# A change to a kernel

A Trainium2 kernel in Tile. Each change is traced through the code before it is run; then its result is given, and at the end why.

## The inputs

From the reference program:

~~~python
D_MODEL = 1024
BATCH = 1
SEQ = 256
DEPTH = 2
D_FF = 2816
NORM_EPS = 1e-6
NSA_HEADS = 8
NSA_KV_HEADS = 2
NSA_GROUP = NSA_HEADS // NSA_KV_HEADS
NSA_HEAD_DIM = 64
CMP_BLOCK = 32
CMP_STRIDE = 16
SEL_BLOCK = 64
SEL_TOPK = 16
WINDOW = 512
Q_BLOCK = 128
ROPE_THETA = 10000.0
FORCE_SCORE = 1e4
SSD_HEADS = 16
SSD_HEAD_DIM = 64
SSD_D_INNER = SSD_HEADS * SSD_HEAD_DIM
SSD_GROUPS = 2
SSD_STATE = 128
SSD_CONV = 4
SSD_CHUNK = 128
SSD_NORM_EPS = 1e-5
RWKV_HEAD_DIM = 64
RWKV_HEADS = D_MODEL // RWKV_HEAD_DIM
DECAY_LORA = 64
AAA_LORA = 64
GATE_LORA = 160
RWKV_GN_EPS = 64e-5
N_EVEN = (DEPTH + 1) // 2
N_ODD = DEPTH // 2
NSA_Q_W = NSA_HEADS * NSA_HEAD_DIM
NSA_KV_W = NSA_KV_HEADS * NSA_HEAD_DIM
SSD_XBC = SSD_D_INNER + 2 * SSD_GROUPS * SSD_STATE
IN_SPLITS = (NSA_Q_W, NSA_KV_W, NSA_KV_W, NSA_KV_W, NSA_KV_W, NSA_KV_W, NSA_KV_W,
             NSA_HEADS * 3, SSD_D_INNER, SSD_XBC, SSD_HEADS)
IN_WIDTH = sum(IN_SPLITS)
MIX_OUT_WIDTH = NSA_Q_W + SSD_D_INNER
def setup_inputs(seed=0):
    out = dict(first_inputs(seed))
    for name, value in second_inputs(seed + 1).items():
        if name != "x":
            out[name + "_2"] = value
    return out
def setup_inputs(seed=0):
    import zlib
    import numpy as np
    out = dict(_drawn_inputs(seed))
    spreads = {}
    factors = {'a_cmp_pe_k': 8.0,
     'a_cmp_pe_v': 8.0,
     'c_w1': 8.0,
     'c_w2': 8.0,
     'c_ln_b': 3.984,
     'norm_g_2': 6.185,
     'lam_q2_2': 8.0,
     'subln_g_2': 8.0,
     'final_g_2': 2.672}
    for name, (base, spread) in spreads.items():
        noise = np.random.default_rng([zlib.crc32(name.encode()), seed]).standard_normal(out[name].shape)
        drawn = base * np.exp(spread * noise) if base else spread * noise
        out[name] = __import__('jax').numpy.asarray(drawn.astype(out[name].dtype))
    for name, factor in factors.items():
        out[name] = (out[name] * factor).astype(out[name].dtype)
    return out
~~~

## The kernel

This version passes the check below. Parts that the changes do not touch are left out, as marked.

~~~python
import itertools
import math
from contextlib import ExitStack
import numpy as np
import concourse.bass as bass
import concourse.tile as tile
from concourse import mybir
F32 = mybir.dt.float32
FR = mybir.dt.float32r
BF = mybir.dt.bfloat16
I32 = mybir.dt.int32
AF = mybir.ActivationFunctionType
OP = mybir.AluOpType
AX = mybir.AxisListType.X
PSUM = bass.MemoryType.PSUM
T = 256
D = 1024
TM = T + 16
F = 2816
KT = D // 128
FT = F // 128
EPS = 1e-6
def _tables():
# ... lines 24 to 33 left out
    for t in range(2):
        c[f"rope{t}"] = np.concatenate([co[t] / 8, si[t] / 8, co[t], si[t]], 1)
# ... lines 36 to 54 left out
    ang2 = (np.arange(TM, dtype=f)[None, :] * inv2[:, None]).astype(f).astype(np.float64)
# ... lines 56 to 70 left out
SHARED = {"qr0", "qr1", "kr0", "kr1", "ropeA", "ropeB", "P", "PT", "R", "E", "yt", "xds", "xd", "state", "ecs", "sq", "zs", "vbd", "yh", "yl"}
UW, NRAW, NHL = 1024, 3, 4
# ... lines 73 to 76 left out
class Net:
# ... lines 78 to 130 left out
    def psum(self, tag="at", bufs=4):
        return self.ps.tile([128, 512], F32, name=self.nm(tag), tag=tag, bufs=bufs)
# ... lines 133 to 136 left out
    def weight(self, src, kt, cols, srcs=None, gain=None):
# ... lines 138 to 140 left out
        for dst, s in srcs(r) if srcs else [(r, src)]:
            nc.sync.dma_start(dst, s)
# ... lines 143 to 145 left out
    def split(self, r, kt, cols, gain=None):
        nc = self.nc
        hi = self.slot("whi", FR, NHL, self.nloc[1])
        lo = self.slot("wlo", FR, NHL, self.nloc[1])
        self.unit += 1
        h = hi[:, : kt * cols].rearrange("p (k c) -> p k c", k=kt)
        l = lo[:, : kt * cols].rearrange("p (k c) -> p k c", k=kt)
        if gain is None:
            nc.scalar.activation(h, r, AF.Copy)
            nc.vector.tensor_tensor(l, r, h, OP.subtract)
        else:
            nc.scalar.activation(h, r, AF.Copy, scale=gain)
            nc.vector.scalar_tensor_tensor(l, r, gain, h, op0=OP.mult, op1=OP.subtract)
        return h, l
    def mm3(self, out, xh, xl, wh, wl, start, stop, w_stationary=False):
        mm = self.nc.tensor.matmul
# ... lines 162 to 170 left out
        V_ = self.nc.vector
# ... lines 172 to 179 left out
        V_.scalar_tensor_tensor(p, p, 2.961082696914673, y, op0=OP.add, op1=OP.mult)
        V_.scalar_tensor_tensor(y, q, 0.9603146314620972, p, op0=OP.add, op1=OP.mult)
        return y
    def rsqrt(self, v, n, tag="rs"):
# ... lines 184 to 232 left out
    def xT(self, t, layer, i, norm=False):
# ... lines 234 to 238 left out
        def evac(k, p):
            g = self.gain(layer, i, k)
            nc.scalar.activation(self.xh[:, k, c], p, AF.Copy, scale=g)
            nc.vector.scalar_tensor_tensor(self.xl[:, k, c], p, g, self.xh[:, k, c], op0=OP.mult, op1=OP.subtract)
# ... lines 243 to 267 left out
    def ffn(self, layer, which, nxt, mid=None):
# ... lines 269 to 273 left out
        with tc.tile_pool(name=self.nm("ffn"), bufs=1) as fp:
# ... lines 275 to 277 left out
            for c in range(6):
# ... lines 279 to 307 left out
                for t in range(2):
# ... lines 309 to 317 left out
                    nc.vector.tensor_tensor(htl[c][:, :, tk], pv, hth[c][:, :, tk], OP.subtract)
# ... lines 319 to 390 left out
    def rope_tok(self, pool, out, src, t, off, dims):
        nc = self.nc
        tab = self.c(f"rope{t}")
# ... lines 394 to 400 left out
        A = pool.tile([128, 512], F32, name=self.nm("ropeA"), tag="t2k", bufs=N2K)
# ... lines 402 to 404 left out
        Av = A[:, :tot * 64].rearrange(f"p ({nd} e) -> p {nd} e", e=64, **kw)
# ... lines 406 to 408 left out
        cb = cb.to_broadcast([128, *dims, 32])
        sb = sb.to_broadcast([128, *dims, 32])
# ... lines 411 to 415 left out
        nc.vector.tensor_tensor(out[..., 0:32], Av[..., 0:32], Bv[..., 0:32], OP.subtract)
# ... lines 417 to 419 left out
    def mixer0(self, nxt):
        nc, a, tc = self.nc, self.a, self.tc
        mm = nc.tensor.matmul
# ... lines 423 to 426 left out
        def tile_(shape, tag, dt=F32, bufs=1):
            if tag in SHARED:
                tag, bufs = "t2k", N2K
            return mp.tile(shape, dt, name=self.nm(tag), tag=tag, bufs=bufs)
# ... lines 431 to 459 left out
        qT = tile_([128, 4, T], "qT")
        kbd = tile_([128, 2, 2, T], "kbd")
        nc.gpsimd.memset(kbd, 0.0)
# ... lines 463 to 475 left out
        for t in range(2):
# ... lines 477 to 479 left out
            self.keys(p, kbd, 0, t)
# ... lines 481 to 489 left out
        for t in range(2):
# ... lines 491 to 494 left out
            nc.vector.tensor_copy(qT[:, :, tk], p.rearrange("p (j c) -> p j c", j=4))
# ... lines 496 to 500 left out
        for t in range(2):
            p = self.tr_psum()
            nc.tensor.transpose(p[:, 256:384], kr[t][:, 2].rearrange("p v e -> p (v e)"), self.ident)
            self.keys(p, kbd, 1, t)
# ... lines 505 to 517 left out
        def attention():
            prep = self.ssd_decays(mp, dtr, pb[:, 1, :], S)
            for _ in self.nsa(mp, kcb, vbd, qT, kbd, V, gates, oTh, oTl, S):
# ... lines 521 to 528 left out
        for ct in range(8, 12, 2):
# ... lines 530 to 540 left out
        one = self.c("le")[:, 127:128]
# ... lines 542 to 544 left out
        def gated(t):
# ... lines 546 to 558 left out
            rs = self.rsqrt(v, 2, "gn")
            rb = self.tr_psum()
            for g in range(2):
                dg = tile_([128, 128], "dg", bufs=2)
                nc.vector.tensor_scalar(dg, self.ident, rs[:, g:g + 1], None, op0=OP.mult)
                mm(rb[:, g * 128:(g + 1) * 128], ones, dg, start=True, stop=True)
            for g in range(2):
                y = xc[:, g * 4:g * 4 + 4, tk]
                nc.vector.tensor_tensor(y, y, rb[:, None, g * 128:(g + 1) * 128].to_broadcast([128, 4, 128]), OP.mult)
                h, l = tile_([128, 4, 128], "yh", FR), tile_([128, 4, 128], "yl", FR)
                nc.scalar.activation(h, y, AF.Copy)
                nc.vector.tensor_tensor(l, y, h, OP.subtract)
# ... lines 571 to 594 left out
    def keys(self, p, kbd, i, t):
        for v in range(2):
            r = slice(v * 64, (v + 1) * 64)
            self.nc.scalar.copy(kbd[r, i, v, t * 128:(t + 1) * 128], p[r, 128 * (i + 1):128 * (i + 2)])
    def compress(self, mp, lhs, w2):
        nc, a = self.nc, self.a
        mm = nc.tensor.matmul
        def tile_(shape, tag, dt=F32, bufs=1):
            return mp.tile(shape, dt, name=self.nm(tag), tag=tag, bufs=bufs)
# ... lines 604 to 606 left out
        for i, n in enumerate("kv"):
# ... lines 608 to 623 left out
            else:
# ... lines 625 to 628 left out
                nc.vector.tensor_tensor(vbd, p[:, None, 256:320].to_broadcast([128, 8, 64]), self.c("vmask")[:, :, None].to_broadcast([128, 8, 64]), OP.mult)
        return kcb, vbd
    def nsa(self, mp, kcb, vbd, qT, kbd, V, gates, oTh, oTl, S):
        nc, a, tc = self.nc, self.a, self.tc
        mm = nc.tensor.matmul
        def tile_(shape, tag, dt=F32, bufs=1):
            if tag in SHARED:
                tag, bufs = "t2k", N2K
            return mp.tile(shape, dt, name=self.nm(tag), tag=tag, bufs=bufs)
# ... lines 638 to 644 left out
        for t in range(2):
            for j in range(4):
                mm(scp[:, t * 128 + j * 32:t * 128 + (j + 1) * 32], qT[:, j, t * 128:(t + 1) * 128], kcb, start=True, stop=True)
        pcT = []
        for t in range(2):
            s = tile_([128, 8, 16], "pc", bufs=2)
            cn = self.c(f"cneg{t}")[:, None, :].to_broadcast([128, 8, 16])
            ck = self.c(f"cok{t}")[:, None, :].to_broadcast([128, 8, 16])
            nc.vector.tensor_tensor(s, scp[:, t * 128:(t + 1) * 128].rearrange("p (h c) -> p h c", h=8), cn, OP.add)
            m = self.small(8, "cm")
            nc.vector.tensor_reduce(m, s, AX, OP.max)
            nc.vector.tensor_tensor(s, s, m[:, :, None].to_broadcast([128, 8, 16]), OP.subtract)
            nc.scalar.activation(s, s, AF.Exp)
            nc.vector.tensor_tensor(s, s, ck, OP.mult)
            nc.vector.tensor_reduce(m, s, AX, OP.add)
# ... lines 660 to 662 left out
            nc.vector.tensor_tensor(s, s, m[:, :, None].to_broadcast([128, 8, 16]), OP.mult)
# ... lines 664 to 669 left out
        for t in range(2):
# ... lines 671 to 673 left out
            for br in range(2):
                P = []
# ... lines 676 to 679 left out
                for u in range(8 // hpb):
                    bank = self.psum()
                    bv = bank.rearrange("p (h k) -> p h k", h=hpb)
                    mm(bv, idr, negr[:, None, 256 - W:256].to_broadcast([128, hpb, W]), start=True, stop=False)
                    for jj in range(hpb // 2):
                        j = u * (hpb // 2) + jj
                        mm(bv[:, 2 * jj:2 * jj + 2, :], qT[:, j, tk], kbd[:, br, :, 0:W], start=False, stop=jj == hpb // 2 - 1)
                    hs = slice(u * hpb, (u + 1) * hpb)
                    nc.vector.tensor_reduce(mx[:, hs], bv, AX, OP.max)
                    nc.vector.tensor_scalar(mx[:, hs], mx[:, hs], -1.0, None, op0=OP.mult)
                    pt = tile_([128, hpb, W], "P", bufs=5)
# ... lines 691 to 702 left out
                    P.append(pt)
                    S["last"] = pt[:, hpb - 1, 0:1]
                    yield
                for kb in range(nk):
                    PT = []
                    for v in range(2):
                        p = self.tr_psum()
                        for j in range(4):
                            pt = P[(2 * j) // hpb]
# ... lines 712 to 724 left out
            nc.vector.tensor_tensor(oTl[:, :, tk], ov, oTh[:, :, tk], OP.subtract)
# ... lines 726 to 746 left out
    def ssd_decays(self, mp, dtr, a_log, S):
        nc = self.nc
        mm = nc.tensor.matmul
        def tile_(shape, tag, dt=F32, bufs=1):
            if tag in SHARED:
                tag, bufs = "t2k", N2K
            return mp.tile(shape, dt, name=self.nm(tag), tag=tag, bufs=bufs)
# ... lines 754 to 759 left out
        nc.vector.scalar_tensor_tensor(dA, dtv, -1.0, ndt[:, None, :].to_broadcast([128, 2, 16]), op0=OP.mult, op1=OP.mult)
        gt, le = self.c("gt"), self.c("le")
        S["ds"] = tile_([128, 16], "ds")
        yield
        for c in range(2):
            for q in range(4):
                h0 = q * 4
                R = tile_([128, 4, 128], "R", bufs=2)
                nc.vector.tensor_tensor(R, dA[:, c, h0:h0 + 4, None].to_broadcast([128, 4, 128]), le[:, None, :].to_broadcast([128, 4, 128]), OP.mult)
# ... lines 769 to 772 left out
                if c == 0:
                    nc.vector.tensor_copy(S["ds"][:, h0:h0 + 4], E[:, :, 127])
                yield
        for g in range(2):
            S["ecs", g] = ecs = tile_([128, 4, 128], "ecs")
            bank = self.psum()
            for i in range(4):
                hp = g * 4 + i
                dbl = tile_([128, 2, 64], "dbl", bufs=2)
                nc.vector.tensor_copy(dbl, dA[:, 1, 2 * hp:2 * hp + 2, None].to_broadcast([128, 2, 64]))
# ... lines 783 to 785 left out
    def ssd(self, mp, xc, dsk, S, c):
        nc = self.nc
        mm = nc.tensor.matmul
        def tile_(shape, tag, dt=F32, bufs=1):
            if tag in SHARED:
                tag, bufs = "t2k", N2K
            return mp.tile(shape, dt, name=self.nm(tag), tag=tag, bufs=bufs)
# ... lines 793 to 798 left out
        nc.vector.tensor_tensor(cbm, p[:, 0:256].rearrange("p (g l) -> p g l", g=2), le[:, None, :].to_broadcast([128, 2, 128]), OP.mult)
        xd = []
        for g in range(2):
# ... lines 802 to 805 left out
            nc.vector.tensor_tensor(xd[g], p.rearrange("p (h e) -> p h e", h=8), S["dt"][:, c, g * 8:(g + 1) * 8, None].to_broadcast([128, 8, 64]), OP.mult)
# ... lines 807 to 813 left out
        for g in range(2):
            yd = self.psum()
            for q in range(2):
                E = S["E", c, g * 2 + q]
                nc.vector.tensor_tensor(E, E, cbm[:, g:g + 1, :].to_broadcast([128, 4, 128]), OP.mult)
# ... lines 819 to 835 left out
            if c == 0:
                xs = tile_([128, 8, 64], "xds")
                nc.vector.tensor_tensor(xs, xd[g], S["ds"][:, g * 8:(g + 1) * 8, None].to_broadcast([128, 8, 64]), OP.mult)
# ... lines 839 to 860 left out
    def m1_low(self, k0, k1):
        V_, n = self.nc.vector, k1 - k0
        r, m = (self.wp.tile([128, UW], F32, name=self.nm("lraw"), tag="raw", bufs=NRAW)[:, 0:n * 288].rearrange("p (k c) -> p k c", k=n) for _ in range(2))
        for c0, c1, i, w in ((0, 64, 1, "c_w1"), (64, 128, 4, "c_a1"), (128, 288, 5, "c_g1")):
            self.nc.sync.dma_start(r[:, :, c0:c1], self.a[w][0].rearrange("(k p) c -> p k c", p=128)[:, k0:k1, :])
            V_.tensor_tensor(m[:, :, c0:c1], r[:, :, c0:c1], self.par[:, i * 8 + k0:i * 8 + k1, None].to_broadcast([128, n, c1 - c0]), OP.mult)
        V_.tensor_tensor(r, r, m, OP.subtract)
# ... lines 868 to 877 left out
    def mixer1(self, nxt):
        nc, a, tc = self.nc, self.a, self.tc
        mm = nc.tensor.matmul
        V_, S_ = nc.vector, nc.scalar
# ... lines 882 to 884 left out
        def tile_(shape, tag, dt=F32, bufs=1):
            return mp.tile(shape, dt, name=self.nm(tag), tag=tag, bufs=bufs)
# ... lines 887 to 905 left out
        V_.tensor_copy(blk.rearrange("p (h e) -> p h e", h=2), hsel[:, :, None].to_broadcast([128, 2, 64]))
# ... lines 907 to 915 left out
        for t in range(2):
            if t:
                hi, lo = (s4([128, KT, 129], n, FR) for n in ("hi", "lo"))
            else:
                hi, lo = hl[0][:, 0], hl[0][:, 1]
            for k0 in (0, 4):
                ks = slice(k0, k0 + 4)
                src = hp[:, ks, t * 128:t * 128 + 129]
                S_.activation(hi[:, ks], src, AF.Copy)
                V_.tensor_tensor(lo[:, ks], src, hi[:, ks], OP.subtract)
            bank = self.psum_p()
            for k in range(KT):
                for i in range(2):
                    c = slice(1 - i, 129 - i)
                    self.mm3(bank[:, 0:288], hi[:, k, c], lo[:, k, c], lw[k][i][0], lw[k][i][1], k + i == 0, k == KT - 1 and i == 1)
# ... lines 931 to 936 left out
        for ks in (slice(0, 4), slice(4, 8)):
            V_.tensor_tensor(xx[:, ks, :], hp[:, ks, 0:256], hp[:, ks, 1:257], OP.subtract)
# ... lines 939 to 945 left out
        def mix(i):
            out = []
            def steps():
                for q in range(2):
                    hi, lo = s4([128, 4, T], "mh", FR), s4([128, 4, T], "ml", FR)
                    out.append((hi, lo))
                    for c in range(2):
# ... lines 953 to 957 left out
                        S_.activation(hi[:, cs], f, AF.Copy)
                        V_.tensor_tensor(lo[:, cs], f, hi[:, cs], OP.subtract)
# ... lines 960 to 974 left out
        at = [s4([128, 4, T], "at") for _ in range(2)]
# ... lines 976 to 1014 left out
        def selection():
            x = s2([8, 512], "sel")
            V_.tensor_copy(x.rearrange("p (h e) -> p h e", h=8), self.ident[0:8, 0:8, None].to_broadcast([8, 8, 64]))
            return x
        def padded(src):
            out = []
            for pr in range(2):
                rs = slice(pr * 64, pr * 64 + 64)
                out.append(s4([128, 4, T], "pad"))
                nc.gpsimd.memset(out[pr][64 - pr * 64:128 - pr * 64], 0.0)
                S_.copy(out[pr][rs], src[rs])
# ... lines 1026 to 1030 left out
        def keys(hf):
# ... lines 1032 to 1055 left out
            for t in range(2):
                tk = slice(t * 128, (t + 1) * 128)
                for pr in range(2):
                    bank = self.psum()
                    for c in range(4):
                        mm(bank[:, c * 128:(c + 1) * 128], at[hf][:, c, tk], Ap[hf][pr][:, c, tk], start=True, stop=True)
                    bv = bank.rearrange("p (c t) -> p c t", c=4)
                    u0 = hf * 8 + pr * 4
# ... lines 1064 to 1077 left out
        def inverses():
# ... lines 1079 to 1082 left out
            for t in range(31, 0, -1):
                w = 32 - t
                tv = tmp[:, 0:t * w].rearrange("p (s w) -> p s w", s=t)
                V_.tensor_tensor(tv, EL[:, 0:t, t:t + 1].to_broadcast([128, t, w]), XE[:, t:t + 1, t:32].to_broadcast([128, t, w]), OP.mult)
# ... lines 1087 to 1102 left out
        def ui(t, h):
            hf, c, pr = h // 8, (h % 8) // 2, h % 2
            return hf * 8 + pr * 4 + c
        def pairs(t, hf, L, R, m, out, bank_of=None):
            tk = slice(t * 128, (t + 1) * 128)
            for pr in range(2):
                bank = (bank_of or self.psum)()
                bv = bank.rearrange("p (c t) -> p c t", c=4)
                for c in range(4):
                    mm(bv[:, c], L[hf][:, c, tk], R[hf][pr][:, c, tk], start=True, stop=True)
                V_.tensor_tensor(out[:, pr], bv, m2[:, m:m + 1, :].to_broadcast([128, 4, 128]), OP.mult)
# ... lines 1114 to 1118 left out
        def sw(name):
            return self.wp.tile([128, 2, 4, 128], F32, name=self.nm(name), tag=next(wtag), bufs=NHL)
        def drive(t, hf):
            KA = pairs(t, hf, kt, Ap, 0, sw("KA"))
            bank = self.psum()
            for i, c, pr in hds:
                mm(bank[:, i * 64:(i + 1) * 64], KA[:, pr, c, :], v(t, hf, i), start=True, stop=True)
# ... lines 1126 to 1171 left out
        V_.transpose(out=T32.rearrange("t u s -> t s u"), in_=XE)
        V_.transpose(out=X32.rearrange("s u t -> s t u"), in_=XE.rearrange("u s t -> u t s"))
        for b in (1, 3):
            nc.gpsimd.memset(X64[b * 32:b * 32 + 32, :, 0:32], 0.0)
        for t in range(2):
            us = slice(t * 16, t * 16 + 16)
            U = s2([128, 16, 32], "U")
            for b in range(2):
                lo, hi = slice(b * 64, b * 64 + 32), slice(b * 64 + 32, b * 64 + 64)
                bank = self.psum()
                bv = bank.rearrange("p (u s) -> p u s", u=16)
                for u in range(16):
                    mm(bv[hi, u, :], ND[lo, t * 16 + u, 32:64], T32[lo, t * 16 + u, :], start=True, stop=True)
                S_.copy(U[hi], bv[hi])
                bank = self.psum()
                bv = bank.rearrange("p (u s) -> p u s", u=16)
                for u in range(16):
                    mm(bv[lo, u, :], U[hi, u, :], X32[hi, t * 16 + u, :], start=True, stop=True)
                V_.tensor_copy(X64[lo, us, 32:64], bv[lo])
# ... lines 1191 to 1199 left out
        def chain(t, hf):
# ... lines 1201 to 1210 left out
            lo, hi = slice(0, 64), slice(64, 128)
            for i, c, pr in hds:
                es = slice(i * 64, (i + 1) * 64)
                mm(bank[lo, es], X64[lo, t * 16 + ui(t, hf * 8 + i), :], rs_[lo, es], start=True, stop=True)
            S_.copy(SA[lo], bank[lo])
            yield
            for i, c, pr in hds:
                es = slice(i * 64, (i + 1) * 64)
                mm(bank[hi, es], N12[t][:, ui(t, hf * 8 + i), :], SA[lo, es], start=True, stop=True)
            V_.tensor_tensor(rs_[hi], rs_[hi], bank[hi], OP.add)
            yield
            bank = self.psum()
            for i, c, pr in hds:
                es = slice(i * 64, (i + 1) * 64)
                mm(bank[hi, es], X64[hi, t * 16 + ui(t, hf * 8 + i), :], rs_[hi, es], start=True, stop=True)
            S_.copy(SA[hi], bank[hi])
            yield
            if t == 0:
                stb = self.psum()
                for c in range(4):
                    for j in range(2):
                        for pr in range(2):
                            i = c * 2 + pr
                            es = slice(i * 64, (i + 1) * 64)
                            mm(stb[pr * 64:pr * 64 + 64, c * 64:(c + 1) * 64], BK[hf][:, j, es], v(t, hf, i) if j else SA[:, es], start=j == 0, stop=j == 1)
                for pr in range(2):
                    rs = slice(pr * 64, pr * 64 + 64)
                    V_.tensor_tensor(S1[hf][rs, :, pr, :], stb[rs, 0:256].rearrange("p (c e) -> p c e", c=4), scs[rs, hf * 4:hf * 4 + 4, None].to_broadcast([64, 4, 64]), OP.mult)
                yield
        def output(t, hf, KR, MB):
            tk = slice(t * 128, (t + 1) * 128)
            yb = self.psum()
            for c in range(4):
# ... lines 1244 to 1246 left out
                for M, W in ((KR, None), (MB, Rs[t, hf])):
                    for pr in range(2):
                        i = c * 2 + pr
                        L = v(t, hf, i) if W is None else W[:, i * 64:(i + 1) * 64]
                        mm(o[pr * 64:pr * 64 + 64], L, M[:, pr, c, :], start=t == 0 and W is None, stop=W is not None)
            Y[t, hf] = yb
        def finish(t, hf):
# ... lines 1254 to 1274 left out
            V_.tensor_tensor(yl[hf][:, :, tk], z, yh[hf][:, :, tk], OP.subtract)
# ... lines 1276 to 1289 left out
        def gates():
            for hf in range(2):
                KR[0, hf] = pairs(0, hf, kt, Rp, 1, sw("KR"), self.psum_p)
                yield
                MB[0, hf] = pairs(0, hf, at, Rp, 1, sw("MB"), self.psum_p)
# ... lines 1295 to 1332 left out
        def first():
            for hf in range(2):
                KR[1, hf] = pairs(1, hf, kt, Rp, 1, big[hf][:, 0], self.psum_p)
                yield
                MB[1, hf] = pairs(1, hf, at, Rp, 1, big[hf][:, 1], self.psum_p)
                yield
        beside(solve(1), first(), 1)
        for hf in range(2):
            output(1, hf, KR[1, hf], MB[1, hf])
        for hf in range(2):
            finish(1, hf)
        self.load_gain(1, 3)
        self.local, self.nloc = (mp, "t4k", N4K), (0, 4)
        run(project(0))
        self.residual(0, banks[0], 1, 3, 1.0)
        nxt(0)
        run(project(1))
        self.residual(1, banks[1], 1, 3, 1.0)
        nxt(1)
    def hy_pre(self, t):
        nc, a = self.nc, self.a
        V_, S_ = nc.vector, nc.scalar
        if t == 0:
            self.hT = self.io.tile([128, KT, TM], F32, name=self.nm("hT"), tag="xh", bufs=1)
            hx = self.io.tile([128, KT * 272], F32, name=self.nm("hx"), tag="xl", bufs=1)
            self.rb0, meta, self.ones = hx[:, 1024:1024 + TM], hx[:16, 0:1024], hx[:, 1536:1664]
            nc.sync.dma_start(meta, a["meta_tokens_2"])
            nc.gpsimd.memset(self.ones, 1.0)
            p = self.tr_psum()
            for k in range(KT):
                nc.tensor.transpose(p[:, k * 16:(k + 1) * 16], meta[:, k * 128:(k + 1) * 128], self.ident[:16, :16])
            V_.tensor_copy(self.hT[:, :, 0:16], p[:, 0:128].rearrange("p (k c) -> p k c", k=8))
            ss = self.small(2, "fss0", F32, 2)
            nc.gpsimd.memset(ss, 0.0)
            for j in range(2):
                junk = self.io.tile([128, 512], BF, name=self.nm("junk"), tag="junk", bufs=1)[:16]
                S_.activation(junk, meta[:, j * 512:(j + 1) * 512], AF.Square, scale=D ** -0.5, accum_out=ss[:16, j:j + 1])
            self.bcast(self.rstd_of(ss, 2, EPS, "frs0"), 16, 0)
        c = slice(16 + t * 128, 144 + t * 128)
        for q in range(2):
            p = self.tr_psum()
            for k in range(4):
                kk = q * 4 + k
                nc.tensor.transpose(p[:, k * 128:(k + 1) * 128], self.x[t][:, kk * 128:(kk + 1) * 128], self.ident)
            V_.tensor_copy(self.hT[:, q * 4:q * 4 + 4, c], p.rearrange("p (k c) -> p k c", k=4))
        self.bcast(self.rstd_x(t), 128, 16 + t * 128)
    def bcast(self, r, n, c0):
        nc = self.nc
        dg = self.small(128, "dg", F32, 2)
        nc.vector.tensor_scalar(dg[:n, :n], self.ident[:n, :n], r[:n], None, op0=OP.mult)
        p = self.tr_psum()
        nc.tensor.matmul(p[:, :n], self.ones[:n], dg[:n, :n], start=True, stop=True)
        nc.scalar.copy(self.rb0[:, c0:c0 + n], p[:, :n])
    def hybrid_setup(self):
        nc, a, tc = self.nc, self.a, self.tc
        V_, S_ = nc.vector, nc.scalar
        hpool = self.hp_ = self.ctx2.enter_context(tc.tile_pool(name=self.nm("hyb"), bufs=1))
        def tile_(shape, tag, dt=F32, bufs=1):
            return hpool.tile(shape, dt, name=self.nm(tag), tag=tag, bufs=bufs)
        self.phase(hpool, 0, 0)
        self.load_pack("h", hpool)
        self.idb, self.negb = tile_([128, 128], "idb", BF), tile_([128, 128], "negb", BF)
        V_.tensor_copy(self.idb, self.ident)
        V_.tensor_copy(self.negb, self.c("neg"))
        lq = tile_([128, 8, 64], "lq")
        for l in range(2):
            for i, n in enumerate(("lam_q1_2", "lam_k1_2", "lam_q2_2", "lam_k2_2")):
                nc.sync.dma_start(lq[:, l * 4 + i, :], a[n][l].partition_broadcast(128))
        self.bfg = tile_([128, 16], "bfg")
        for l in range(2):
            nc.sync.dma_start(self.bfg[:, l * 8:l * 8 + 8], a["b_forget_2"][l].partition_broadcast(128))
        V_.tensor_tensor(lq[:, 0:8:2, :], lq[:, 0:8:2, :], lq[:, 1:8:2, :], OP.mult)
        ls = tile_([128, 4], "ls")
        V_.tensor_reduce(ls, lq[:, 0:8:2, :], AX, OP.add)
        S_.activation(ls, ls, AF.Exp)
        self.nlam, self.sub = tile_([128, 2], "nlam"), tile_([128, 8], "sub")
        for l in range(2):
            li = 0.8 - 0.6 * math.exp(-0.3 * l)
            V_.tensor_tensor(self.nlam[:, l:l + 1], ls[:, 2 * l + 1:2 * l + 2], ls[:, 2 * l:2 * l + 1], OP.subtract)
            V_.tensor_scalar(self.nlam[:, l:l + 1], self.nlam[:, l:l + 1], -li, None, op0=OP.add)
# ... lines 1413 to 1419 stand in the diff
        nc.gpsimd.memset(self.fq, 0.0)
        for pr in range(2):
            nc.gpsimd.memset(self.fq[64 - pr * 64:65 - pr * 64, :, pr, :], 1.0)
    def hybrid(self, layer, out):
        nc, a, tc = self.nc, self.a, self.tc
        mm = nc.tensor.matmul
        V_, S_ = nc.vector, nc.scalar
        hpool = self.hp_
        def tile_(shape, tag, dt=F32, bufs=1):
            return hpool.tile(shape, dt, name=self.nm(tag), tag=tag, bufs=bufs)
        win = a["w_in_2"][layer].rearrange("(k p) c -> p k c", p=128)
        wout = a["w_out_2"][layer].rearrange("(k p) c -> p k c", p=128)
        hT, last = self.hT, layer == 1
        q0 = 16 if last else 0
        xh, xl = tile_([128, KT, TM], "xh", FR), tile_([128, KT, TM], "xl", FR)
        stat = self.psum() if layer else None
        for k in range(KT):
            if layer:
                sq = tile_([128, TM], "sq", bufs=2)
                S_.activation(sq, hT[:, k, :], AF.Square)
                mm(stat[:, :TM], self.ones, sq, start=k == 0, stop=k == KT - 1)
            g = self.gT[:, 96 + layer * 8 + k:97 + layer * 8 + k]
            S_.activation(xh[:, k, :], hT[:, k, :], AF.Copy, scale=g)
            V_.scalar_tensor_tensor(xl[:, k, :], hT[:, k, :], g, xh[:, k, :], op0=OP.mult, op1=OP.subtract)
        def proj(c0, n, evac, t0=0):
            units = [self.weight(win[:, u * 4:(u + 1) * 4, c0:c0 + n], 4, n) for u in range(2)]
            for q in range((n + 127) // 128):
                w = min(128, n - q * 128)
                bank = self.psum_p()
                for k in range(KT):
                    wh, wl = units[k // 4]
# ... lines 1451 to 1457 stand in the diff
        kblk = [(0, 16), (16, 128), (144, 128)]
        vraw = []
        def evac_v0(q, b):
            vraw.append(tile_([128, TM], "vraw", bufs=4))
            S_.copy(vraw[-1], b)
        def values(w, c, vt):
            p = self.tr_psum()
            for i, (t0, n) in enumerate(kblk):
                nc.tensor.transpose(p[:n, i * 128:(i + 1) * 128], vt[:, t0:t0 + n], self.ident)
            cs = slice(c * 128, (c + 1) * 128)
            S_.copy(Vt[:, w, 1:3, cs], p[:, 128:384].rearrange("p (i c) -> p i c", i=2))
            S_.copy(Vt[:16, w, 0, cs], p[:16, 0:128])
        for b in range(2):
            proj(1024 + b * 256, 256, evac_v0)
        if layer:
            v = tile_([128, TM], "rv")
            V_.tensor_scalar(v, stat[:, :TM], 1.0 / D, EPS, op0=OP.mult, op1=OP.add)
            rb = self.rsqrt_wide(tile_, v, "rb")
        else:
            rb = self.rb0
# ... lines 1478 to 1484 stand in the diff
                S_.copy(sw[q * 32:(q + 1) * 32], bank[o:o + 32])
# ... lines 1486 to 1498 stand in the diff
                    V_.tensor_tensor(fq[rs, c + q, pr, q0:], b[rs], rb[rs, q0:], OP.mult)
            return f
        def evac_fk(c):
            def f(q, b):
                V_.tensor_tensor(kbd[lo, c + q, 0, :], b[lo], rb[lo], OP.mult)
                V_.tensor_tensor(kbd[hi, c + q, 1, :], b[hi], rb[hi], OP.mult)
            return f
        def evac_v(w, c):
            def f(q, b):
                vt = tile_([128, TM], "vT", bufs=2)
                V_.tensor_tensor(vt, b, rb, OP.mult)
                values(w, c + q, vt)
            return f
        def decays():
            lg = tile_([8, TM], "lg")
            proj(4096, 8, lambda q, b: V_.tensor_tensor(lg, b, rb[:8], OP.mult))
            p = self.tr_psum()
            toks = [(0, 128), (128, 128), (256, 16)]
            fx = tile_([128, 24], "fx")
            nc.gpsimd.memset(fx, 0.0)
            for i, (t0, n) in enumerate(toks):
                nc.tensor.transpose(p[:n, i * 8:i * 8 + 8], lg[:, t0:t0 + n], self.ident[:8, :8])
                V_.tensor_tensor(fx[:n, i * 8:i * 8 + 8], p[:n, i * 8:i * 8 + 8], self.bfg[:n, layer * 8:layer * 8 + 8], OP.add)
            nf = self.softplus(fx, 24, -1.0)
            le = self.c("le")
            cm = self.psum()
            for i, (t0, n) in enumerate(toks):
                for jj in range(i + 1):
                    m = toks[jj][1]
                    mm(cm[:8, t0:t0 + n], nf[:m, jj * 8:jj * 8 + 8], le[:m, :n] if jj == i else self.ones[:m, :n], start=jj == 0, stop=jj == i)
# ... lines 1529 to 1538 stand in the diff
            for s in range(8):
                scores(bank[:16, s * 16:(s + 1) * 16], w * 8 + s, 0, 16, 16)
            b = bank[:16, 0:128].rearrange("p (s k) -> p s k", s=8)
            m, P = self.small(8, "am")[:16], tile_([16, 8, 16], "PA")
            V_.tensor_reduce(m, b, AX, OP.max)
            V_.tensor_tensor(P, b, m[:, :, None].to_broadcast([16, 8, 16]), OP.subtract)
            S_.activation(P, P, AF.Exp, scale=0.125)
            V_.tensor_reduce(m, P, AX, OP.add)
            V_.reciprocal(m, m)
            if w == 0:
                V_.tensor_scalar(m[:, 1:8:2], m[:, 1:8:2], self.nlam[:16, layer:layer + 1], None, op0=OP.mult)
            V_.tensor_tensor(P, P, m[:, :, None].to_broadcast([16, 8, 16]), OP.mult)
            if w == 0:
                V_.tensor_tensor(P[:, 0:8:2, :], P[:, 0:8:2, :], P[:, 1:8:2, :], OP.add)
            p = self.tr_psum()
            PT = tile_([16, 8, 16], "PAT", bufs=2)
            for s in range(0, 8, 2 - w):
                nc.tensor.transpose(p[:16, s * 16:(s + 1) * 16], P[:, s, :], self.ident[:16, :16])
            pv = p[:16, 0:128].rearrange("p (s k) -> p s k", s=8)
            S_.copy(PT[:, 0:8:2 - w], pv[:, 0:8:2 - w])
            return PT
        def probs(s, r):
            bank = self.psum()
            blks = ((bank[:, 0:144], 16, 144, 0), (bank[:, 144:416], 144, TM, 144))
            m = self.small(2, "um")
            P = tile_([128, 416], "P", bufs=5)
            for i, (o, t0, k1, c0) in enumerate(blks):
                scores(o, s, t0, 128, k1)
                V_.tensor_reduce(m[:, i:i + 1], o, AX, OP.max)
            V_.tensor_scalar(m, m, -0.125, None, op0=OP.mult)
            for i, (o, t0, k1, c0) in enumerate(blks):
                S_.activation(P[:, c0:c0 + k1], o, AF.Exp, scale=0.125, bias=m[:, i:i + 1], accum_out=r[:, i:i + 1])
            V_.reciprocal(r, r)
            return P
        def unit(w, c, PT):
            ct = w * 4 + c
            r = [self.small(2, "ur") for _ in range(2)]
            P = [probs(ct * 2 + j, r[j]) for j in range(2)]
            cols = (slice(0, 144), slice(144, 416))
            if w == 0:
                V_.tensor_scalar(r[1], r[1], self.nlam[:, layer:layer + 1], None, op0=OP.mult)
            for i, s in enumerate(cols):
                V_.tensor_scalar(P[0][:, s], P[0][:, s], r[0][:, i:i + 1], None, op0=OP.mult)
                if w == 0:
                    V_.scalar_tensor_tensor(P[0][:, s], P[1][:, s], r[1][:, i:i + 1], P[0][:, s], op0=OP.mult, op1=OP.add)
                else:
                    V_.tensor_scalar(P[1][:, s], P[1][:, s], r[1][:, i:i + 1], None, op0=OP.mult)
            tr = nc.tensor.transpose
            T1 = []
            p0 = self.tr_psum()
            T0 = tile_([16, 2, 2, 128], "T0", bufs=2)
            n = w + 1
            for j in range(n):
                for i, c0 in enumerate((0, 144)):
                    o = (j * 2 + i) * 128
                    tr(p0[:16, o:o + 128], P[j][:, c0:c0 + 16], self.ident)
            S_.copy(T0[:, 0:n], p0[:16, 0:n * 256].rearrange("p (j i c) -> p j i c", j=n, i=2))
            for j in range(n):
                p1 = self.tr_psum()
                for i, c0 in enumerate((16, 160, 288)):
                    tr(p1[:, i * 128:(i + 1) * 128], P[j][:, c0:c0 + 128], self.ident)
                T1.append(tile_([128, 384], "T1", bufs=3))
                V_.tensor_copy(T1[j], p1[:, 0:384])
            ob = self.psum()
            o = [ob[j * 64:j * 64 + 64] if w else ob for j in range(n)]
            cs = [slice(c * 128 + j * 64, c * 128 + j * 64 + 64) if w else slice(c * 128, c * 128 + 128) for j in range(n)]
            if not last:
                for j in range(n):
                    mm(o[j][:, 0:16], Vt[:16, w, 0, cs[j]], PT[:, c * 2 + j, :], start=True, stop=True)
            for j in range(n):
                mm(o[j][:, 16:TM], Vt[:16, w, 0, cs[j]], T0[:, j].rearrange("p i c -> p (i c)"), start=True, stop=False)
            for j in range(n):
                mm(o[j][:, 16:TM], Vt[:, w, 1, cs[j]], T1[j][:, 0:256], start=False, stop=False)
            for j in range(n):
                mm(o[j][:, 144:TM], Vt[:, w, 2, cs[j]], T1[j][:, 256:384], start=False, stop=True)
            S_.copy(oT[:, ct, q0:], ob[:, q0:TM])
        for c in range(4):
            V_.tensor_tensor(vraw[c], vraw[c], rb, OP.mult)
            values(0, c, vraw[c])
        for b in range(2):
            proj(b * 256, 256, evac_q(b * 2), q0)
            proj(512 + b * 256, 256, evac_k(b * 2))
        PT = None if last else first_rows(0)
        for c in range(4):
            unit(0, c, PT)
        st = self.psum()
        for c in range(4):
            sq = tile_([128, TM], "sq", bufs=2)
            S_.activation(sq[:, q0:], oT[:, c, q0:], AF.Square)
            mm(st[c * 32:(c + 1) * 32, q0:TM], self.ones[:, 0:32], sq[:, q0:], start=True, stop=True)
        v = tile_([128, TM], "rv")
        V_.tensor_scalar(v[:, q0:], st[:, q0:TM], 1.0 / 128, EPS, op0=OP.mult, op1=OP.add)
        rs = self.rsqrt_wide(tile_, v, "rs", q0)
        for c in range(4):
            b = self.psum()
            mm(b[:, q0:TM], self.row0[:, c, :], rs, start=True, stop=True)
            V_.scalar_tensor_tensor(oT[:, c, q0:], oT[:, c, q0:], self.sub[:, layer * 4 + c:layer * 4 + c + 1], b[:, q0:TM], op0=OP.mult, op1=OP.mult)
# ... lines 1636 to 1642 stand in the diff
        for c in range(4):
            unit(1, c, PT)
        zs = {}
        def evac_z(c):
            def f(q, b):
                z, th = tile_([128, TM], "z", bufs=8), tile_([128, TM], "sq", bufs=2)
                zs[c + q] = z
                V_.scalar_tensor_tensor(z[:, q0:], b, 0.5, rb[:, q0:], op0=OP.mult, op1=OP.mult)
                S_.activation(th[:, q0:], z[:, q0:], AF.Tanh)
                V_.scalar_tensor_tensor(z[:, q0:], th[:, q0:], 1.0, z[:, q0:], op0=OP.add, op1=OP.mult)
            return f
        for b in range(4):
            proj(1536 + b * 256 if b < 2 else 3584 + (b - 2) * 256, 256, evac_z(b * 2), q0)
        yh, yl = tile_([128, KT, TM], "Vt", FR), tile_([128, KT, TM], "xl", FR)
        for c in range(8):
            V_.tensor_tensor(oT[:, c, q0:], oT[:, c, q0:], zs[c][:, q0:], OP.mult)
            S_.activation(yh[:, c, q0:], oT[:, c, q0:], AF.Copy)
            V_.tensor_tensor(yl[:, c, q0:], oT[:, c, q0:], yh[:, c, q0:], OP.subtract)
        if not last:
            for b in range(4):
                units = [self.weight(wout[:, u * 4:(u + 1) * 4, b * 256:(b + 1) * 256], 4, 256) for u in range(2)]
                for q in range(2):
                    bank = self.psum_p()
                    for k in range(KT):
                        wh, wl = units[k // 4]
                        cs = slice(q * 128, (q + 1) * 128)
                        self.mm3(bank[:, :TM], yh[:, k, :], yl[:, k, :], wh[:, k % 4, cs], wl[:, k % 4, cs], k == 0, k == KT - 1, True)
                    ct = b * 2 + q
                    V_.tensor_tensor(hT[:, ct, :], hT[:, ct, :], bank[:, :TM], OP.add)
            return
        fg = tile_([128, D], "fg")
        nc.sync.dma_start(fg, a["final_g_2"].partition_broadcast(128))
        units = []
        banks = [[self.psum() for _ in range(2)] for _ in range(2)]
        def run(k, t, j):
            h, l = units[k]
            tk = slice(16 + t * 128, 144 + t * 128)
            js = slice(j * 512, (j + 1) * 512)
            self.mm3(banks[t][j], yh[:, k, tk], yl[:, k, tk], h[:, 0, js], l[:, 0, js], k == 0, k == KT - 1)
            if k == 0:
                for i in range(4):
                    mm(banks[t][j][:, i * 128:(i + 1) * 128], hT[:, j * 4 + i, tk], self.ident, start=False, stop=False)
        for k in range(KT):
            units.append(self.weight(wout[:, k:k + 1, :], 1, 1024))
            if k < 4:
                for t in range(2):
                    for j in range(2):
                        run(k, t, j)
        for t in range(2):
            for j in range(2):
                for k in range(4, KT):
                    run(k, t, j)
            ss = self.small(2, "rss", F32, 2)
            for j in range(2):
                junk = self.io.tile([128, 512], BF, name=self.nm("junk"), tag="junk", bufs=1)
                S_.activation(junk, banks[t][j], AF.Square, scale=D ** -0.5, accum_out=ss[:, j:j + 1])
            r = self.rstd_of(ss, 2, EPS, "res")
            for j in range(2):
                s = slice(j * 512, (j + 1) * 512)
                V_.scalar_tensor_tensor(self.x[t][:, s], banks[t][j], r, fg[:, s], op0=OP.mult, op1=OP.mult)
                nc.sync.dma_start(out[t * 128:(t + 1) * 128, s], self.x[t][:, s])
    def rsqrt_wide(self, tile_, v, tag, q0=0):
        y, w, p, q = (tile_([128, TM], n)[:, q0:] for n in (tag, "rw", "rp", "rq"))
        return self.rsqrt_steps(y, w, p, q, v[:, q0:])
def build(tc, a, out):
    with ExitStack() as ctx:
        n = Net(ctx, tc, a)
        n.load_const()
        pre = n.ffn_pre(0, 1)
        for t in range(2):
            pre(t)
        n.ffn(0, 1, n.m0_pre)
        with ExitStack() as n.ctx2:
            n.mixer0(n.ffn_pre(0, 2))
        n.ffn(0, 2, n.ffn_pre(1, 1))
        n.ffn(1, 1, n.m1_pre, n.m1_mid)
        with ExitStack() as n.ctx2:
            n.mixer1(n.ffn_pre(1, 2))
        n.ffn(1, 2, n.hy_pre)
        with ExitStack() as n.ctx2:
# ... lines 1723 to 1739 left out
~~~

## The check

Each version is built for the chip and then run in the instruction-level simulator with its race detector on. The run must end, and the outputs must be finite and agree with the reference within bounds. A version can fail by a data race, a semaphore race, a deadlock, NaN or inf, wrong values, a read of memory that it has not written, or a refusal by the build. The simulator fills memory that was never written with NaN and refuses most reads of bytes that still belong to an earlier tile. Tile gives a tile its slot at its first write; tiles of one tag take their slots in the order in which the code first writes them, while other ready work may be reordered; a deadlock over slots is found when the kernel is built.

## Change 1, to the kernel above

~~~diff
--- before.py
+++ after.py
@@ -1413,7 +1413,7 @@
             V_.tensor_scalar(self.sub[:, 4 * l:4 * l + 4], self.gT[:, 112 + 4 * l:116 + 4 * l], 1.0 - li, None, op0=OP.mult)
         self.row0 = tile_([128, 4, 128], "row0")
         V_.tensor_copy(self.row0, self.ident[:, 0:128:32, None].to_broadcast([128, 4, 128]))
-        self.kbd = tile_([128, 8, 2, TM], "kbd")
+        self.kbd = tile_([128, 4, 2, TM], "kbd")
         for pr in range(2):
             nc.gpsimd.memset(self.kbd[64 - pr * 64:128 - pr * 64, :, pr, :], 0.0)
         self.fq = tile_([128, 4, 2, TM], "fq")
@@ -1451,7 +1451,7 @@
                     cs = slice(q * 128, q * 128 + w)
                     self.mm3(bank[:w, t0:TM], xh[:, k, t0:], xl[:, k, t0:], wh[:, k % 4, cs], wl[:, k % 4, cs], k == 0, k == KT - 1, True)
                 evac(q, bank[:w, t0:TM])
-        qT, fq = tile_([128, 4, TM], "qT"), self.fq
+        qT, kT, fq = tile_([128, 4, TM], "qT"), tile_([128, 4, TM], "kT"), self.fq
         kbd = self.kbd
         Vt = tile_([128, 2, 3, 512], "Vt")
         oT = tile_([128, 8, TM], "oT")
@@ -1478,7 +1478,7 @@
         cosr, sinr = tile_([128, TM], "cosr"), tile_([128, TM], "sinr")
         V_.tensor_tensor(cosr, self.c("hcos"), rb, OP.mult)
         V_.tensor_tensor(sinr, self.c("hsin"), rb, OP.mult)
-        def rope(bank, outs, t0):
+        def rope(bank, out, t0):
             sw = tile_([128, TM], "sw", bufs=2)[:, t0:]
             for q in range(4):
                 o = (q ^ 1) * 32
@@ -1486,13 +1486,12 @@
             A = tile_([128, TM], "ra", bufs=2)[:, t0:]
             V_.tensor_tensor(A, bank, cosr[:, t0:], OP.mult)
             V_.tensor_tensor(sw, sw, sinr[:, t0:], OP.mult)
-            for rs, dst in outs:
-                V_.tensor_tensor(dst[rs], A[rs], sw[rs], OP.add)
-        lo, hi, al = slice(0, 64), slice(64, 128), slice(0, 128)
+            V_.tensor_tensor(out, A, sw, OP.add)
+        lo, hi = slice(0, 64), slice(64, 128)
         def evac_q(c):
-            return lambda q, b: rope(b, [(al, qT[:, c + q, q0:])], q0)
+            return lambda q, b: rope(b, qT[:, c + q, q0:], q0)
         def evac_k(c):
-            return lambda q, b: rope(b, [(lo, kbd[:, c + q, 0, :]), (hi, kbd[:, c + q, 1, :])], 0)
+            return lambda q, b: rope(b, kT[:, c + q, :], 0)
         def evac_fq(c):
             def f(q, b):
                 for pr, rs in enumerate((lo, hi)):
@@ -1529,10 +1528,14 @@
             nf8 = tile_([8, TM], "nf8")
             S_.activation(nf8, cm[:8, :TM], AF.Copy, scale=8.0)
             for pr in range(2):
-                nc.sync.dma_start(kbd[64 - pr * 64:65 - pr * 64, 4:8, pr, :], nf8[pr:8:2])
+                nc.sync.dma_start(kbd[64 - pr * 64:65 - pr * 64, :, pr, :], nf8[pr:8:2])
         def scores(o, s, t0, n, k1):
             w, ct, j = s // 8, s // 2, s % 2
-            mm(o[:, 0:k1], (fq[:, ct - 4, j] if w else qT[:, ct])[:, t0:t0 + n], kbd[:, ct, j, 0:k1], start=True, stop=False)
+            if w:
+                mm(o[:, 0:k1], fq[:, ct - 4, j, t0:t0 + n], kbd[:, ct - 4, j, 0:k1], start=True, stop=False)
+            else:
+                rs = (lo, hi)[j]
+                mm(o[:, 0:k1], qT[rs, ct, t0:t0 + n], kT[rs, ct, 0:k1], start=True, stop=False)
             mm(o[:, k1 - n:k1], self.idb[:n, :n], self.negb[:n, :n], start=False, stop=True)
         def first_rows(w):
             bank = self.psum()
@@ -1636,7 +1639,7 @@
         decays()
         for b in range(2):
             proj(2048 + b * 256, 256, evac_fq(b * 2), q0)
-            proj(2560 + b * 256, 256, evac_fk(4 + b * 2))
+            proj(2560 + b * 256, 256, evac_fk(b * 2))
         for b in range(2):
             proj(3072 + b * 256, 256, evac_v(1, b * 2))
         PT = None if last else first_rows(1)
~~~

### Trace

1. The diff, hunk by hunk.
- 1413: `self.kbd` shrinks from [128, 8, 2, TM] to [128, 4, 2, TM], tag "kbd"; its memset loop keeps its text.
- 1451: a new tile `kT` [128, 4, TM], F32, tag "kT", one buffer.
- 1478 and 1486: `rope` takes one destination `out`; the slice `al` is dropped; `evac_q` writes `qT`, `evac_k` writes `kT`.
- 1529: the DMA of `nf8` targets `kbd[..., :, pr, :]` instead of `4:8`.
- `scores`: w=1 reads `kbd[:, ct - 4, j]`; w=0 contracts over 64 partitions, `qT[rs, ct]` against `kT[rs, ct]`, with `rs = (lo, hi)[j]`.
- 1636: `evac_fk(4 + b * 2)` becomes `evac_fk(b * 2)`.

2. Space. TM is 272. The old `kbd` took 8·2·272·4 = 17408 bytes per partition and the new one takes 8704. `kT` adds 4·272·4 = 4352. The net is 4352 bytes less, so growth is no question.

3. Does the smaller `kbd` get every byte before it is read? The memset for pr=0 covers partitions 64 to 127 and for pr=1 partitions 0 to 63, over all four blocks. `evac_fk(c)` writes `kbd[lo, c + q, 0, :]` and `kbd[hi, c + q, 1, :]`, with c = 0, 2 and q = 0, 1, so blocks 0 to 3. The DMA writes partition 64 for pr=0 and partition 0 for pr=1. `scores` for s=8 has ct=4 and reads block 0; for s=15 it has ct=7 and reads block 3. Complete and in bounds.

4. DMA shape. The destination is one partition by 4 by 272 elements, and `nf8[pr:8:2]` is 4 rows by 272. The old `4:8` gave the same shape. This closes.

5. `kT`: who writes it? `proj(512 + b * 256, 256, evac_k(b * 2))` calls `evac` for q = 0, 1, so blocks 0 to 3. Each `rope(..., 0)` writes all 128 partitions and 272 columns. Those calls precede `first_rows(0)` and `unit(0, c, PT)`. In layer 1 `kT` is a new tile in the same slot, first written after layer 0's scores in code order, and Tile holds it for the release. `qT` is written from q0; with `last`, t0 is 16 or 144, never 0. No unwritten read.

6. `rope` operands: for t0=16, `A` and `sw` are 256 wide and `qT[:, c + q, 16:]` is 256 wide. For keys all three are 272 wide. All start at partition 0, so the VectorE quadrant rule is met. `al` has no other use in `hybrid` as printed.

7. Values. The old w=0 product used all 128 rows of `qT` against a block whose other 64 rows were zero. The new one sums the 64 rows of head j directly, which is the same number. Both operands begin at partition 0 or at partition 64, so the row position is consistent. The arithmetic closes.

8. PSUM bits. Each `scores` opens with start=True and closes its own columns with the mask matmul before the next head starts. A later `first_mm` therefore clears bits of finished columns only. No group is left open.

9. Row tiles, now that K is 64. Question: do matmuls from different row groups write one bank? The Trainium skill's TensorE page says that matmuls on distinct row groups run concurrently in the array, starting about 4 ns apart. Its PSUM page adds that different row tiles cannot access one bank at the same time and that software must keep them apart; measured in one tiling mode on one bank × quadrant, this raised `PSUM_COLLISION` or gave wrong sums.

10. `probs` by hand, w=0. One bank serves one s. For s=1: K=64 on rows 64 to 127 into columns 0 to 143, then the mask `idb[:128, :128]` on all 128 rows, then K=64 on rows 64 to 127 into columns 144 to 415, then the mask again. Each neighbour shares rows 64 to 127, so these are not disjoint row tiles. For s=0 the shared rows are 0 to 63. Heads j=0 and j=1 call `self.psum()` separately and get separate live tiles. Nothing found here.

11. `first_rows(0)` by hand, layer 0 (`last` false). A single `bank = self.psum()` takes all eight heads: `scores(bank[:16, s * 16:(s + 1) * 16], w * 8 + s, 0, 16, 16)`. The TensorE order is:
- s=0: K=64, rows 0 to 63, columns 0 to 15; then the mask `idb[:16, :16]`, rows 0 to 15, same columns.
- s=1: K=64, rows 64 to 127, columns 16 to 31; then the mask, rows 0 to 15, columns 16 to 31.
- s=4: rows 0 to 63, columns 64 to 79; s=7: rows 64 to 127, columns 112 to 127, then the mask on rows 0 to 15.
All write partitions 0 to 15, which is quadrant 0 of one bank.

12. Is anything ordering these? The mask of s=0 (row group 0) and the K=64 matmul of s=1 (row groups 2 and 3) use disjoint rows, so the array might run them together, if their different tile heights do not prevent it. The next mask, again on row group 0, accumulates onto columns 16 to 31, which that matmul might then still be writing. Tile gives two TensorE instructions queue order only, and that does not cover different row tiles in one bank. In-order completion does not keep their writes out of the same cycle. Columns differ in the first pair, yet the rule is by bank × quadrant. Before the change the K=64 matmul was K=128, which overlapped every row group and so serialised with the mask.

13. One doubt: the K=16 mask and the K=64 matmul are of different tile heights, and the measured collision is for one tiling mode. The general sentence quoted from the vendor has no such limit, and the Trainium skill does not say that a change of tile height drains the array. The two K=64 tiles, lo and hi, are separated by only one short mask matmul. The suspicion stays open against the change.

14. Neighbouring code: `chain` takes a fresh bank before its `X64[hi]` matmuls. The U loop does mix `ND[lo]` and `X64` row tiles, but a fresh `bank = self.psum()` stands before each. In `unit`, the `Vt[:16]` matmuls and the K=128 ones share row group 0. Nothing printed puts disjoint row tiles into one bank, so no printed line shows that the check tolerates it.

15. Weighing. Space, indices, coverage, lifetimes and values close. The remaining fault is in `first_rows(0)`: matmuls of row groups 0 and 2–3 write one PSUM bank and quadrant with nothing between them. The forecast is a PSUM bank conflict between TensorE writes in layer 0, with residual doubt over whether the differing tile heights count.

Verdict before the run: it fails with a data race (chance of passing: 33 in 100).

### Result

The version failed with a data race.

~~~text
PsumBankConflict: PSUM bank conflict (core 0): PE WRITE(at_2242_11581) and the earlier PE WRITE(at_2242_11581) both use PSUM bank 7, partitions 0-31, and nothing orders them: the earlier instruction is PE instruction #6392 and engine PE is only synchronized with PE instructions through #6343. PSUM collision: two Tensor Engine matmuls from different row tiles (stationary operands at SBUF partitions 0 and 64, tiling mode 64x32) write the same PSUM bank quadrant (partitions 0-15 and 0-15) without ordering. The PE array runs different row tiles of one tiling mode concurrently; on trn2 this is NRT error 1004 (PSUM_COLLISION) at 4 or more fp32 columns per matmul and silently wrong sums at 1-2 columns.
Prior Instruction I-11582 :  PE Matmult out=[dt.float32@at_2242_11581_set:[[512, 16], [1, 16]]] in=[dt.float32@kT_2165_11094_set:[[1088, 64], [1, 16]], dt.float32@qT_2164_11093_set:[[1088, 64], [1, 16]]] start_tensor_calc=True stop_tensor_calc=False tile_size=(64, 32) tile_position=(0, 0) 
Current Instruction I-11584 :  PE Matmult out=[dt.float32@at_2242_11581_set+16:[[512, 16], [1, 16]]] in=[dt.float32@kT_2165_11094_set+69632:[[1088, 64], [1, 16]], dt.float32@qT_2164_11093_set+69632:[[1088, 64], [1, 16]]] start_tensor_calc=True stop_tensor_calc=False tile_size=(64, 32) tile_position=(64, 0) 
~~~

## Trying a fix

Steps 11 to 13 found it: I-11582 (s=0, `kT` from partition 0) and I-11584 (s=1, offset 69632 = 64·1088, partition 64) are 64x32 row tiles in bank 7, partitions 0-15. Parity needs its own bank; the masks should follow their head's rows.

~~~diff
--- before.py
+++ after.py
@@ -1537,13 +1537,17 @@
                 rs = (lo, hi)[j]
                 mm(o[:, 0:k1], qT[rs, ct, t0:t0 + n], kT[rs, ct, 0:k1], start=True, stop=False)
-            mm(o[:, k1 - n:k1], self.idb[:n, :n], self.negb[:n, :n], start=False, stop=True)
+            g = j * 64 if w == 0 and n == 16 else 0
+            ms = slice(g, g + n)
+            mm(o[:, k1 - n:k1], self.idb[ms, ms], self.negb[ms, ms], start=False, stop=True)
         def first_rows(w):
-            bank = self.psum()
+            banks = [self.psum() for _ in range(2)]
             for s in range(8):
-                scores(bank[:16, s * 16:(s + 1) * 16], w * 8 + s, 0, 16, 16)
-            b = bank[:16, 0:128].rearrange("p (s k) -> p s k", s=8)
+                o = (s // 2) * 16
+                scores(banks[s % 2][:16, o:o + 16], w * 8 + s, 0, 16, 16)
             m, P = self.small(8, "am")[:16], tile_([16, 8, 16], "PA")
-            V_.tensor_reduce(m, b, AX, OP.max)
-            V_.tensor_tensor(P, b, m[:, :, None].to_broadcast([16, 8, 16]), OP.subtract)
+            for j in range(2):
+                b = banks[j][:16, 0:64].rearrange("p (s k) -> p s k", s=4)
+                V_.tensor_reduce(m[:, j:8:2], b, AX, OP.max)
+                V_.tensor_tensor(P[:, j:8:2, :], b, m[:, j:8:2, None].to_broadcast([16, 4, 16]), OP.subtract)
             S_.activation(P, P, AF.Exp, scale=0.125)
             V_.tensor_reduce(m, P, AX, OP.add)
~~~

In `first_rows(0)` even heads and their masks start at partition 0 in one bank, odd ones at partition 64 in another, so neither of these banks mixes row tiles. Two of the four `at` slots are live, each released by its VectorE reads. The odd mask block [64:80, 64:80] should equal [:16, :16], since `probs` uses the same causal mask over 128 rows; `neg` itself is left out. The strided slices of `m` and `P` and later faults in `probs` are the small remaining risks. Chance of passing: 88 in 100.

The patched version passed the check.

The run confirms that banks split by head parity, together with the moved masks, pass the check; the patched version was not run on a chip. This cures the fault and keeps the whole change. It costs a second `at` slot, also for w=1, where 128-row operands did not need it. The mask shift was not tested alone. It relied on the left-out `neg`, as the forecast admitted. The printed code shows no other place to mend.

## Why change 1 failed

The deciding rule is on the Trainium skill's PSUM page: different row tiles may not access one PSUM bank at the same time, and software must order them. Disjoint columns do not help, because the collision is per bank and quadrant.

The passing kernel contracted `qT[:, ct]` with `kbd[:, ct, j, 0:k1]` over 128 rows, so no two heads were different row tiles.

Whether a chip is at risk is not shown: the page measured error 1004 at four or more fp32 columns, and these matmuls write 16, though no measurement shown has a mask matmul between the two. This kernel on a chip is not run.

The trace in hindsight. The forecast was right. Steps 9, 11 and 12 decided it. Step 12 put the weight on the mask of s=0 against the K=64 matmul of s=1; the message names the two K=64 matmuls, which step 13 mentions only in passing.

Step 14 is false in "`ND[lo]` and `X64` row tiles": the U loop multiplies `ND[lo]` by `T32[lo]` and `U[hi]` by `X32[hi]`, while `X64` there is named only as the copy's destination. Its point about fresh banks stands. Step 8 is too broad for `probs`: there the mask matmul covers only the last 128 of a block's 144 or 272 columns. Step 8's conclusion stands: nothing is added to the remaining columns after the first matmul, and the mask matmul has stop=True.

The first result settles that, for this check, one intervening mask does not order the lo and hi tiles. It leaves step 13's doubt, a 16-row mask against a 64-row tile, unsettled; the patched version removes that pair too, so its pass does not answer it.

To carry over. When a matmul's contraction is cut from 128 partitions to parts that lie in different row groups, such as halves starting at 0 and 64, list every matmul that writes each PSUM bank and check that unordered ones from different row tiles of one tiling mode never share a bank and quadrant, even at disjoint columns.
